# A change to a kernel

A Trainium2 kernel in Tile. Each change is traced through the code before it is run; then its result is given, and at the end why.

## The inputs

From the reference program:

~~~python
D_MODEL = 1024
BATCH = 1
SEQ = 1024
DEPTH = 1
DEC_BATCH = 8
DEC_SEQ = 16
PAST_LEN = 256
CHUNK = 64
EPS = 1e-6
CONV_W = 4
A_WIDTH = D_MODEL // 4
B_WIDTH = D_MODEL // 2
C_WIDTH = D_MODEL - A_WIDTH - B_WIDTH
A_HEADS = 4
A_HEAD_DIM = A_WIDTH // A_HEADS
LRU_C = 8.0
B_HEAD_DIM = 64
B_HEADS = B_WIDTH // B_HEAD_DIM
B_GROUPS = 2
B_HPG = B_HEADS // B_GROUPS
B_STATE = 128
B_CONV_DIM = B_WIDTH + 2 * B_GROUPS * B_STATE
C_HEADS = 4
C_KDIM = C_WIDTH // C_HEADS
C_VDIM = C_WIDTH // C_HEADS
D_FF = ((-(-8 * D_MODEL // 3)) + 255) // 256 * 256
SPLIT_SIZES = (A_WIDTH, A_WIDTH, B_WIDTH, B_CONV_DIM, B_HEADS, C_WIDTH, C_WIDTH, C_WIDTH, C_WIDTH)
SPLIT_IDX = tuple(int(v) for v in np.cumsum(SPLIT_SIZES)[:-1])
IN_COLS = sum(SPLIT_SIZES)
kernel_name = "hymba_rglru_ssd_hgrn2_stream_step"
~~~

The reference program's inputs, by name, type and shape:

~~~text
x_prompt: float32 [1, 1024, 1024]
x_sample: float32 [8, 16, 1024]
state_rglru_conv: float32 [1, 8, 3, 256]
state_rglru_h: float32 [1, 8, 256]
state_ssd_conv: float32 [1, 8, 3, 1024]
state_ssd: float32 [1, 8, 8, 64, 128]
state_hgrn: float32 [1, 8, 4, 64, 64]
norm1_w: float32 [1, 1024]
w_in: float32 [1, 1024, 3080]
rglru_conv_w: float32 [1, 4, 256]
rglru_conv_b: float32 [1, 256]
rglru_wa: float32 [1, 4, 64, 64]
rglru_ba: float32 [1, 256]
rglru_wx: float32 [1, 4, 64, 64]
rglru_bx: float32 [1, 256]
rglru_lambda: float32 [1, 256]
ssd_conv_w: float32 [1, 4, 1024]
ssd_conv_b: float32 [1, 1024]
ssd_dt_bias: float32 [1, 8]
ssd_a_log: float32 [1, 8]
ssd_d: float32 [1, 8]
ssd_norm_w: float32 [1, 512]
hgrn_lb: float32 [1, 256]
hgrn_norm_w: float32 [1, 256]
w_out: float32 [1, 1024, 1024]
norm2_w: float32 [1, 1024]
w_ffn_gate: float32 [1, 1024, 2816]
w_ffn_up: float32 [1, 1024, 2816]
w_ffn_down: float32 [1, 2816, 1024]
final_norm_w: float32 [1024]
~~~

## The kernel

This version passes the check below. Parts that the changes do not touch are left out, as marked.

~~~python
from contextlib import ExitStack
import numpy as np
import concourse.bass as bass
import concourse.tile as tile
from concourse import mybir
from concourse import bacc as _bacc
from concourse._compat import with_exitstack
from concourse.bass_utils import run_bass_kernel_spmd
F32 = mybir.dt.float32
F32R = mybir.dt.float32r
BF16 = mybir.dt.bfloat16
U8 = mybir.dt.uint8
AF = mybir.ActivationFunctionType
ALU = mybir.AluOpType
P = 128
D = 1024
KD = 8
NCHUNK = 3
TPC = 3
CH = TPC * P
NT = NCHUNK * TPC
NTOK = NT * P
NB = 8
DS = 16
DFF = 2816
NF = DFF // P
EPS = 1e-6
NLEV = 7
CORR = [1.0, 1.0 / 3, 1.0 / 5, 1.0 / 7, 1.0 / 9, 1.0 / 11, 1.0 / 13, 1.0 / 15]
V_N1, V_N2, V_CWA, V_CBA, V_BA, V_BX, V_LAM, V_CWB, V_CBB, V_FN = 0, 8, 16, 24, 26, 28, 30, 32, 64, 72
NV = 80
M_UP, M_US, M_BONE, M_SEQ, M_HS, M_RS = 0, 128, 256, 384, 392, 394
NM = 522
POS = [3, 0, 1, 2, 4, 5, 6, 7, 8]
TCARGS = dict(schedule_with_timeline_sim=True)
MPR = 2000
SB = 6
XB = 2
FM = 3
PB = dict(a=2, b=2, c=3, d=1)
TQ = 1
SQ = 1
PRI = 3000
WV = 4
def _consts():
    i = np.arange(P)
    seq = i // DS
    up = (i[:, None] <= i[None, :]).astype(np.float32)
    same = (seq[:, None] == seq[None, :]).astype(np.float32)
    m = np.zeros((P, NM), np.float32)
    m[:, M_UP:M_UP + P] = up
    m[:, M_US:M_US + P] = up * same
    m[:, M_BONE:M_BONE + P] = same
    m[:, M_SEQ:M_SEQ + NB] = seq[:, None] == np.arange(NB)[None, :]
    m[:, M_HS:M_HS + 2] = (i // 64)[:, None] == np.arange(2)[None, :]
    m[:, M_RS:M_RS + P] = i % DS != 0
    lev = np.zeros((P, NLEV, 64), np.float32)
    for li in range(NLEV):
        h = 64 >> li
        t = i.reshape(-1, 2, h)[:, 1].reshape(-1)
        lev[:, li] = (i[:, None] // (2 * h) == t[None, :] // (2 * h)) & ((i[:, None] // h) % 2 == 0)
    return np.concatenate([np.eye(P, dtype=np.float32), np.ones((P, P), np.float32), m], 1), lev
@with_exitstack
def hybrid_step(ctx, tc, xT, xTp, vec, rows, nrow, wch, wtk0, wtk1, wout, wgate, wup, wdown,
# ... lines 65 to 67 left out
    V, S, G, T = nc.vector, nc.scalar, nc.gpsimd, nc.tensor
    dma = nc.sync.dma_start
    cp = ctx.enter_context(tc.tile_pool(name="cp", bufs=1))
    xp = ctx.enter_context(tc.tile_pool(name="xp", bufs=1))
    wp = ctx.enter_context(tc.tile_pool(name="wp", bufs=3))
    io = ctx.enter_context(tc.tile_pool(name="io", bufs=1))
    ps = ctx.enter_context(tc.tile_pool(name="ps", bufs=1, space=bass.MemoryType.PSUM))
    dp = ctx.enter_context(tc.tile_pool(name="dp", bufs=1, space=bass.MemoryType.DRAM))
    ffd = dp.tile([NF, P, NTOK], F32, tag="ffd", name="ffd")
    x1d = dp.tile([P, KD, NTOK], F32, tag="x1d", name="x1d")
    xbcd = dp.tile([NT, P, 8 * P], F32, tag="xbcd", name="xbcd")
    zd = dp.tile([NT, P, 512], F32, tag="zd", name="zd")
    vod = dp.tile([NT, P, 512], F32, tag="vod", name="vod")
    qkbd = dp.tile([NT, P, 6 * P], F32, tag="qkbd", name="qkbd")
    mixd = dp.tile([NCHUNK, P, 2, KD, CH], F32, tag="mixd", name="mixd")
    ad = dp.tile([72, P], F32, tag="acd", name="acd")
    p1 = tc.tile_pool(name="p1", bufs=1)
    cio = cp.tile([P, 2 * P], F32, name="cio")
    vc = cp.tile([P, NV], F32, name="vc")
    cst = cp.tile([P, 4], F32, name="cst")
    V.memset(cst[:, 0:1], -0.5)
    V.memset(cst[:, 1:2], 0.5)
    V.memset(cst[:, 2:3], float(np.exp(1.0)))
    ident, ones = cio[:, 0:P], cio[:, P:2 * P]
    n1 = vc[:, V_N1:V_N1 + 8]
    n2 = vc[:, V_N2:V_N2 + 8]
    fn = vc[:, V_FN:V_FN + 8]
    rstd1 = cp.tile([P, NT], F32, name="rstd1")
    rrow = cp.tile([P, NTOK], F32, name="rrow")
    def bank(tag, name, shape):
        n = int(np.prod(shape))
        t = ps.tile([P, 512], F32, tag=tag, name=name, bufs=PB[tag])
        v = t[:, 0:n]
        if len(shape) == 2:
            v = v.rearrange("p (a b) -> p a b", b=shape[1])
        elif len(shape) == 3:
            v = v.rearrange("p (a b c) -> p a b c", b=shape[1], c=shape[2])
        return v
    def mm(out, lhsT, rhs, start=True, stop=True):
        T.matmul(out, lhsT, rhs, start=start, stop=stop)
    def mm3(out, a, b, start, stop):
        (ah, al), (bh, bl) = a, b
        T.matmul(out, ah, bh, start=start, stop=False)
        T.matmul(out, ah, bl, start=False, stop=False)
        T.matmul(out, al, bh, start=False, stop=stop)
    def feed():
        return tc.high_priority(offset=PRI)
    wcount, pcount, bcount = [0], [0], [0]
    def load_w(src, n, name, spare=False):
        raw = wp.tile([P, 1056], F32, tag="wraw", name=f"wr_{name}", bufs=2)
        if spare:
            hi, lo = [pg.tile([P, 1024], F32R, tag=t, name=f"wx_{t}") for t in ("s1p", "g1")]
        else:
            hi = wp.tile([P, 1056], F32R, tag="whi", name=f"wh_{name}")
            lo = wp.tile([P, 1056], F32R, tag="wlo", name=f"wl_{name}")
        with feed():
            dma(raw[:, 0:n], src)
            S.activation(hi[:, 0:n], raw[:, 0:n], AF.Copy)
            wcount[0] += 1
            e = V if wcount[0] % WV == 0 else G
            e.tensor_tensor(lo[:, 0:n], raw[:, 0:n], hi[:, 0:n].bitcast(F32), ALU.subtract)
        return hi, lo
    def wk(w, k, n):
        return w[0][:, k * n:(k + 1) * n], w[1][:, k * n:(k + 1) * n]
    def powc(out, x, c):
        n = x.shape[1]
        G.tensor_tensor(out, x, cst[:, c:c + 1].to_broadcast([P, n]), ALU.pow)
    def rstd_from(out, ss, n):
        V.tensor_scalar(out, ss, 1.0 / n, EPS, ALU.mult, ALU.add)
        powc(out, out, 0)
    def split(dst_hi, dst_lo, src, eng):
        S.activation(dst_hi, src, AF.Copy)
        eng.tensor_tensor(dst_lo, src, dst_hi.bitcast(F32), ALU.subtract)
    pr = p1.__enter__()
    cm = pr.tile([P, NM], F32, name="cm")
    lev = pr.tile([P, NLEV, 64], U8, name="lev")
    rw = pr.tile([P, 24], F32, name="rw")
    nwr = pr.tile([P, 768], F32, name="nwr")
    wbd = pr.tile([P, 4, P], F32, name="wbd")
# ... lines 147 to 150 left out
    def load_cm():
        if "cm" not in st:
            st["cm"] = dma(cio, cmat[:, 0:2 * P])
    def row_scale(rs, sq, c, name):
        load_cm()
        pc = bank("d", f"pss{name}", [TPC])
        for i in range(TPC):
            for j, x in enumerate(sq):
                mm(pc[:, i:i + 1], x[:, i * P:(i + 1) * P], ones[:, 0:1], j == 0, j == len(sq) - 1)
        rstd_from(rs, pc, D)
        dg = io.tile([P, CH], F32, tag="tq", name=f"dg{name}", bufs=TQ)
        for i in range(TPC):
            V.tensor_scalar(dg[:, i * P:(i + 1) * P], ident, rs[:, i:i + 1], None, ALU.mult)
        pb = bank("d", f"prr{name}", [CH])
        mm(pb, ones, dg)
        V.tensor_copy(rrow[:, c * CH:(c + 1) * CH], pb)
    def add_sq(sq, x, k, name, eng):
        if k == 0:
            S.activation(sq, x, AF.Square)
        else:
            tq = io.tile([P, CH], F32, tag="tq", name=f"tq{name}_{k}", bufs=TQ)
            S.activation(tq, x, AF.Square)
            eng.tensor_tensor(sq, sq, tq, ALU.add)
    def slot(c, name, dt=F32R):
        return xp.tile([P, 2, KD, CH], dt, tag=f"hT{c}", name=name)
    def norm1(c):
        hT = slot(c, f"hT{c}")
        st["hT", c] = hT
        xg = []
        for k in range(0, KD, 3):
            n = min(3, KD - k)
            x = pr.tile([P, 3, CH], F32, tag="S", name=f"xk{c}_{k}", bufs=SB)
            dma(x[:, 0:n, :], xT[c, :, k * CH:(k + n) * CH].rearrange("p (k s) -> p k s", s=CH))
            xg.append(x[:, 0:n, :])
            for j in range(n):
                w = n1[:, k + j:k + j + 1]
                S.activation(hT[:, 0, k + j, :], x[:, j, :], AF.Copy, scale=w)
                V.scalar_tensor_tensor(hT[:, 1, k + j, :], x[:, j, :], w, hT[:, 0, k + j, :].bitcast(F32),
                                       ALU.mult, ALU.subtract)
        for g, x in enumerate(xg):
            S.activation(x, x, AF.Square)
            if g:
                sq = xg[0][:, 0:x.shape[1], :]
                (V if c == 0 else G).tensor_tensor(sq, sq, x, ALU.add)
        row_scale(rstd1[:, c * TPC:(c + 1) * TPC], [xg[0][:, j, :] for j in range(3)], c, f"1{c}")
    def ch_tile(m, name):
        w = st.pop(("w", name), None) or load_w(wch[m], 1024, name)
        for c in range(NCHUNK):
            hT = st["hT", c]
            tg = "a"
            if name[0] in "fq":
                tg = "aabbccc"[pcount[0] % 7]
                pcount[0] += 1
            pm = bank(tg, f"pm{name}_{c}", [CH])
            for k in range(KD):
                mm3(pm, wk(w, k, P), (hT[:, 0, k, :], hT[:, 1, k, :]), k == 0, k == KD - 1)
            yield c, pm
    def tok_piece(w, n, name, ts=range(NT)):
        for t in ts:
            hT, i = st["hT", t // TPC], t % TPC
            pm = bank("a", f"pt{name}_{t}", [n])
            for k in range(KD):
                mm3(pm, (hT[:, 0, k, i * P:(i + 1) * P], hT[:, 1, k, i * P:(i + 1) * P]),
                    wk(w[k // 4], k % 4, n), k == 0, k == KD - 1)
            yield t, pm
    def stile(name, dt=F32):
        return pr.tile([P, NTOK], dt, tag="S", name=name, bufs=SB)
    def plain_tile(m, name):
        out = stile(name)
        for c, pm in ch_tile(m, name):
            cs = slice(c * CH, (c + 1) * CH)
            with feed():
                V.tensor_tensor(out[:, cs], pm, rrow[:, cs], ALU.mult)
        return out
    def conv_tile(m, q, cw, cb, name):
        out = stile(name)
        raw = pr.tile([P, NB * 19 + 3 + 1024], F32, tag="raw", name=f"raw{name}")
        rs = raw[:, 0:NB * 19].rearrange("p (b s) -> p b s", s=19)
        rp = raw[:, NB * 19:]
        G.tensor_copy(rs[:, :, 0:3], cvs[:, q])
        G.memset(rp[:, 0:3], 0.0)
        for c, pm in ch_tile(m, name):
# ... lines 233 to 249 left out
    def mix_a(j):
# ... lines 251 to 253 left out
        t1, t2 = stile(f"a1_{j}"), stile(f"a2_{j}")
# ... lines 255 to 260 left out
        t4, t3 = stile(f"a4_{j}"), stile(f"a3_{j}")
        S.activation(t4, t1, AF.Exp, bias=sp2[:, 2 + j:3 + j], scale=sp2[:, 2 + j:3 + j])
        S.activation(t1, t1, AF.Tanh, bias=sp2[:, j:j + 1], scale=sp2[:, j:j + 1])
# ... lines 264 to 271 left out
        sm = pr.tile([P, NB], F32, tag="sm", name=f"sm{j}")
# ... lines 273 to 285 left out
        S.activation(t4, t4, AF.Tanh, scale=float(np.sqrt(2.0 / np.pi)))
# ... lines 287 to 290 left out
        for hl, v in enumerate((yh, yl)):
            for p, t, n in ((0, 1, 3), (3, 0, 1), (4, 4, 2), (6, 6, 3)):
                dma(mixd[p // TPC, :, hl, j, p % TPC * P:(p % TPC + n) * P], v[:, t * P:(t + n) * P].bitcast(F32))
    def to_tiles(dst, src):
        dma(dst.rearrange("t p s -> p t s"), src.rearrange("p (t s) -> p t s", s=P))
    def proj_f(j):
        f = plain_tile(14 + j, f"f{j}")
        ct, bc = stile(f"ct{j}"), stile(f"bc{j}")
        S.activation(ct, f, AF.Tanh, scale=0.5)
        S.activation(ct, ct, AF.Abs)
        S.activation(ct, ct, AF.Ln, bias=cst[:, 1:2], scale=0.5)
# ... lines 302 to 309 left out
    def proj_q(j):
        q = plain_tile(12 + j, f"q{j}")
        S.activation(q, q, AF.Silu)
        to_tiles(qkbd[:, :, j * P:(j + 1) * P], q)
    def proj_vdt():
        w = [load_w(wtk0[h], 1056, f"t0{h}") for h in range(2)]
        for t, pm in tok_piece(w, 264, "v"):
            r = rstd1[:, t:t + 1]
            sg = pr.tile([P, 256], F32, tag="stg", name=f"vs{t}", bufs=2)
            with feed():
                V.scalar_tensor_tensor(dtr[:, t * 8:t * 8 + 8], pm[:, 0:8], r, dtb, ALU.mult, ALU.add)
                S.activation(sg, pm[:, 8:264], AF.Copy, scale=r)
                dma(vod[t, :, 0:256], sg)
    def proj_gate(w, name, dst, ts=range(NT)):
        for t, pm in tok_piece(w, 256, name, ts):
            sg = pr.tile([P, 256], F32, tag="stg", name=f"gs{name}{t}", bufs=2)
            th = pr.tile([P, 256], F32, tag="th", name=f"th{name}{t}", bufs=2)
            with feed():
                S.activation(sg, pm, AF.Copy, scale=rstd1[:, t:t + 1])
                S.activation(th, sg, AF.Tanh, scale=0.5)
                V.scalar_tensor_tensor(sg, th, 1.0, sg, ALU.add, ALU.mult)
                dma(dst[t], sg)
    def proj_og():
        w = [load_w(wtk1[2, h], 1024, f"t3{h}") for h in range(2)]
        proj_gate(w, "og", vod[:, :, 256:512])
    def proj_z():
        for c in range(NCHUNK):
            for g in range(2):
                w = [load_w(wtk1[g, h], 1024, f"t1{g}{h}{c}") for h in range(2)]
                proj_gate(w, f"z{g}", zd[:, :, g * 256:g * 256 + 256], range(c * TPC, (c + 1) * TPC))
    def proj_xbc():
        for m in range(8):
            x = conv_tile(4 + m, 2 + m, [vc[:, V_CWB + j * 8 + m:V_CWB + j * 8 + m + 1] for j in range(4)],
                          vc[:, V_CBB + m:V_CBB + m + 1], f"b{m}")
            with feed():
                S.activation(x, x, AF.Silu)
            to_tiles(xbcd[:, :, m * P:(m + 1) * P], x)
    def halves(ap, m):
        v = ap.rearrange("p j (b two m) -> p (j b) two m", two=2, m=m)
        return v[:, :, 0, :], v[:, :, 1, :]
    def mix_c(t):
        samp, first = t == 0, t == 1
        qkb = pr.tile([P, 6, P], F32, tag="ld1", name=f"qkb{t}", bufs=2)
        dma(qkb.rearrange("p a s -> p (a s)"), qkbd[t])
        vo = pr.tile([P, 512], F32, tag="ld2", name=f"vo{t}", bufs=2)
# ... lines 355 to 358 left out
        l0 = 3 if samp else 0
        for lg in range(l0, NLEV, 2):
            ls = range(lg, min(lg + 2, NLEV))
            W = pr.tile([P, 2, 2, P], F32, tag="W", name=f"W{t}_{lg}", bufs=2)
# ... lines 363 to 370 left out
            Q = qbd[(lg // 2) % 2]
# ... lines 372 to 387 left out
        qe = pr.tile([P, 2, P], F32, tag="qe", name=f"qe{t}")
        ke = pr.tile([P, 2, P], F32, tag="ke", name=f"ke{t}")
        G.tensor_tensor(qe, q, kk, ALU.mult)
        pd = bank("b", f"pd{t}", [4])
        for j in range(2):
            mm(pd[:, j * 2:j * 2 + 2], qe[:, j, :], hsel)
        d0 = pr.tile([P, 4], F32, tag="d0", name=f"d0{t}")
# ... lines 395 to 397 left out
        ebl = pr.tile([P, 2, nb], F32, tag="ebl", name=f"ebl{t}")
        bv = bt.rearrange("p j (b s) -> p (j b) s", s=w)
# ... lines 400 to 405 left out
        qx = pr.tile([P, 2, P], F32, tag="qx", name=f"qx{t}")
# ... lines 407 to 411 left out
        kt = pr.tile([P, 256], F32, tag="kt", name=f"kt{t}")
        S.activation(kt, pk.rearrange("p a b -> p (a b)"), AF.Copy)
        po = [bank("c", f"po{t}_{r}", [2, 64]) for r in range(2)]
        if samp:
            sc0 = pr.tile([P, 2, NB, 64], F32, tag="S", name="sc0", bufs=SB)
# ... lines 417 to 430 left out
        if samp:
            V.tensor_tensor(sc0.rearrange("p j b v -> p (j b) v"), sc0.rearrange("p j b v -> p (j b) v"),
                            ebl.rearrange("p j b -> p (j b)").unsqueeze(2).to_broadcast([P, 16, 64]), ALU.mult)
            for j in range(2):
                pn = bank("c", f"pnc{j}", [NB, 64])
                for hh in range(2):
                    h = 2 * j + hh
                    for b in range(0, NB, 4):
                        vm = pr.tile([P, 4, 64], F32, tag="th", name=f"vm{h}{b}", bufs=2)
# ... lines 440 to 455 left out
        o = pr.tile([P, 4, 64], F32, tag="oc", name=f"oc{t}")
# ... lines 457 to 461 left out
        ss = pr.tile([P, 1], F32, tag="ssc", name=f"ssc{t}", bufs=2)
# ... lines 463 to 466 left out
        pm = bank("d", f"pmc{t}", [2, P])
        for j in range(2):
            T.transpose(pm[:, j, :], of[:, j * P:(j + 1) * P], ident)
        mo = pr.tile([P, 2, 2, P], F32R, tag="mo", name=f"mo{t}")
# ... lines 471 to 491 left out
    NH = 8 * NT
    def ssd_steps():
# ... lines 494 to 497 left out
        pb = bank("d", "pacs", [2, NH])
# ... lines 499 to 509 left out
        at = pr.tile([NH, P], F32, tag="sm2", name="acT")
        V.tensor_copy(at, pt[0:NH, :])
        dma(ad, at)
        dab = pr.tile([P, NB, 8], F32, tag="oc", name="dab")
# ... lines 514 to 518 left out
    def mix_b(t, last):
        samp, first = t == 0, t == 1
# ... lines 521 to 523 left out
        cs = slice(i * P, (i + 1) * P)
        bcount[0] += 1
        if bcount[0] % 2:
            wk6 = [pr.tile([P, 1024], F32, tag="S", name=f"wb{t}_{j}", bufs=SB) for j in range(6)]
        else:
            wk6 = [st["ws"][:, j, :] for j in range(6)]
        xb = wk6[0].rearrange("p (m s) -> p m s", s=P)
# ... lines 531 to 534 left out
        for g in range(2):
            L = wk6[2][:, g * 512:g * 512 + 512].rearrange("p (h s) -> p h s", s=P)
# ... lines 537 to 554 left out
        for g in range(2):
            L = Lg[g]
# ... lines 557 to 566 left out
        if samp:
            for b in range(NB):
# ... lines 569 to 575 left out
                bm = pr.tile([P, 2, P], F32, tag="ke", name=f"bm{b}")
# ... lines 577 to 596 left out
        py = bank("c", f"py{t}", [8, 64])
# ... lines 598 to 608 left out
        ss = pr.tile([P, 2], F32, tag="ssb", name=f"ssb{t}", bufs=2)
# ... lines 610 to 617 left out
        pm = bank("d", f"pmb{t}", [4, P])
# ... lines 619 to 630 left out
    def mixt(c):
        mT = slot(2 - c, f"mT{c}")
        st["mT", c] = mT
        for hl in range(2):
            for ks in ((0, 2), (6, 8)):
                G.dma_start(mT[:, hl, ks[0]:ks[1], :], mixd[c, :, hl, ks[0]:ks[1], :])
        for hl in range(2):
            G.dma_start(mT[:, hl, 2:6, 0:2 * P], mixd[c, :, hl, 2:6, 0:2 * P])
    def w_out(c):
        mT = st["mT", c]
        cs = slice(c * CH, (c + 1) * CH)
        sq = io.tile([P, CH], F32, tag="sq", name=f"sq2{c}", bufs=SQ)
        for m in range(KD):
            if m % 3 == 0:
                xg = io.tile([P, 1280], F32, tag="xTin", name=f"xr{c}_{m}", bufs=XB)
                n = min(3, KD - m)
                dma(xg[:, 0:n * CH], xTp[c, :, m * CH:(m + n) * CH])
            xr = xg[:, m % 3 * CH:(m % 3 + 1) * CH]
            w = load_w(wout[m], 1024, f"o{m}{c}")
            pm = bank("a", f"pw{c}_{m}", [CH])
            for k in range(KD):
                mm3(pm, wk(w, k, P), (mT[:, 0, k, :], mT[:, 1, k, :]), k == 0, k == KD - 1)
            with feed():
                V.tensor_tensor(xr, xr, pm, ALU.add)
                dma(x1d[:, m, cs], xr)
                add_sq(sq, xr, m, f"2{c}", V)
        r = io.tile([P, TPC], F32, tag="r2", name=f"r2_{c}", bufs=2)
        row_scale(r, [sq], c, f"2{c}")
# ... lines 659 to 663 left out
    levf = pr.tile([P, NLEV, 64], F32, tag="raw", name="levf")
# ... lines 665 to 671 left out
    cvs = pr.tile([P, 10, NB, 3], F32, name="cvs")
    dma(cvs[:, 0:2], sca)
    dma(cvs[:, 2:10], scb)
    cvp = pr.tile([P, 10, 3], F32, name="cvp")
    h0t = pr.tile([P, 2, NB], F32, name="h0t")
    dma(h0t, h0)
    hca = pr.tile([P, 2], F32, name="hca")
    hb = cp.tile([P, 4], F32, name="hb")
    V.tensor_scalar(hb, vc[:, V_BA:V_BA + 4], 0.5, None, ALU.mult)
    spt = pr.tile([P, 4 * NH], F32, name="spt")
    nl = cp.tile([P, 4], F32, name="nl")
    V.tensor_scalar(nl[:, 0:2], vc[:, V_LAM:V_LAM + 2], -1.0, None, ALU.mult)
    softplus(nl[:, 2:4], nl[:, 0:2], spt, 2)
    sp2 = cp.tile([P, 4], F32, name="sp2")
    V.tensor_scalar(sp2[:, 0:2], nl[:, 2:4], 2.0, None, ALU.mult)
    V.tensor_scalar(sp2[:, 2:4], nl[:, 2:4], -4.0, None, ALU.mult)
    arow = cp.tile([P, 8], F32, name="arow")
    G.tensor_tensor(arow, cst[:, 2:3].to_broadcast([P, 8]), rw[:, 8:16], ALU.pow)
    V.tensor_scalar(arow, arow, -1.0, None, ALU.mult)
    Sb = pr.tile([P, 512], F32, name="Sb")
    Sc = pr.tile([P, 2, 64], F32, name="Sc")
    att_c = [pr.tile([P, 4, P], F32, name=f"attc{j}") for j in range(2)]
    for a in att_c:
        G.memset(a, 0.0)
    qbd = [pr.tile([P, 2, 2, 2, 64], F32, name=f"qbd{j}") for j in range(2)]
    for a in qbd:
        G.memset(a, 0.0)
    zw = [pr.tile([P, 2, 240], F32, name=f"zw{j}") for j in range(2)]
    for a in zw:
        G.memset(a, 0.0)
    dtr = pr.tile([P, NH], F32, name="dtr")
    sml = pr.tile([P, 6, NH], F32, name="sml")
    etb = pr.tile([P, NB, 8], F32, name="etb")
# ... lines 705 to 726 left out
    st["ws"] = xp.tile([P, 6, 1024], F32, tag="hT0", name="ws")
    st["s0f"] = xp.tile([P, NB, 512], F32, tag="hT1", name="s0f")
    dma(st["s0f"], s0b)
    for c in range(NCHUNK):
        ts = [POS.index(c * TPC + i) for i in range(TPC)]
        for t in ts:
            if t == ts[-1]:
                mixt(c)
            with tc.high_priority(offset=MPR):
                mix_b(t, t == ts[-1])
        if c == 1:
            w_out(0)
    p1.__exit__(None, None, None)
    w_out(1)
    pg = ctx.enter_context(tc.tile_pool(name="p2", bufs=1))
    BN, BO = (256, 320), (0, 512)
    B0 = [pg.tile([P, 2, 7, 256], F32R, tag=f"b0_{k}", name=f"b0_{k}") for k in range(4)]
    B1 = []
    B11, B21, B22, T1, T4, T2, T3 = range(7)
    def b_part(s, k, hl, lo, n):
        if s == 0:
            return B0[k][:, hl, lo:lo + n, :]
        u = k * 2 + hl
        if lo < 3:
            t, o = (0, u * 3) if u < 5 else (1, 0) if u == 5 else (2, (u - 6) * 3)
        else:
            t, o = (0, 15) if u == 0 else (1, 3 + (u - 1) * 4) if u < 5 else (2, 6 + (u - 5) * 4)
        o += lo - (3 if lo >= 3 else 0)
        return B1[t][:, o * 320:(o + n) * 320].rearrange("p (j s) -> p j s", s=320)
    def build(s):
        n, o = BN[s], BO[s]
        if s == 0:
            x0 = xp.tile([P, 4, 4, 256], F32, tag="hT2", name="x0")
        else:
            B1.extend(xp.tile([P, 19 * 320], F32R, tag=f"hT{j}", name=f"b1_{j}") for j in range(3))
        for k in range(4):
            if s == 0:
                t = x0[:, k]
            else:
                t = (pg if k % 3 == 0 else io).tile([P, 1280], F32, tag=("xb", "xTin", "xTin")[k % 3], name=f"xb{k}",
                                                    bufs=(1, XB, XB)[k % 3])
                t = t.rearrange("p (j s) -> p j s", s=n)
            for j, kk, h in ((0, k, 0), (1, k + 4, 0), (2, k + 4, 1), (3, k, 1)):
                dma(t[:, j, :], x1d[:, kk, o + h * n:o + h * n + n])
                V.scalar_tensor_tensor(t[:, j, :], t[:, j, :], n2[:, kk:kk + 1], rrow[:, o + h * n:o + h * n + n],
                                       ALU.mult, ALU.mult)
            split(b_part(s, k, 0, 0, 3), b_part(s, k, 1, 0, 3), t[:, 0:3, :], V if s else G)
            for d, x, z in ((0, 3, 0), (3, 2, 3), (2, 2, 0), (1, 1, 2)):
                V.tensor_tensor(t[:, d, :], t[:, x, :], t[:, z, :], ALU.subtract)
            split(b_part(s, k, 0, 3, 4), b_part(s, k, 1, 3, 4), t, V)
    def a_parts(w, pair, name, single):
        def pairs(src, nm, eng=G):
            hi = wp.tile([P, 1056], F32R, tag="whi", name=f"ah_{nm}")[:, 0:1024]
            lo = wp.tile([P, 1056], F32R, tag="wlo", name=f"al_{nm}")[:, 0:1024]
            split(hi, lo, src, eng)
            return hi, lo
        with feed():
            ra, rb = [wp.tile([P, 1056], F32, tag="wraw", name=f"wr_{name}{j}", bufs=2)[:, 0:1024] for j in range(2)]
            for j, r in enumerate((ra, rb)):
                dma(r, w[2 * pair + j])
            s1 = pg.tile([P, 512], F32, tag="s1", name=f"s1_{name}")
            s1p = pg.tile([P, 2, 512], F32R, tag="s1p", name=f"s1p_{name}")
            g0 = pairs(ra, f"{name}0")
            V.tensor_tensor(s1, rb[:, 0:512], rb[:, 512:1024], ALU.add)
            V.tensor_tensor(rb[:, 0:512], ra[:, 0:512], rb[:, 0:512], ALU.subtract)
            V.tensor_tensor(ra[:, 0:512], s1, ra[:, 0:512], ALU.subtract)
            V.tensor_tensor(ra[:, 512:1024], ra[:, 512:1024], ra[:, 0:512], ALU.subtract)
            g2 = pairs(ra, f"{name}2")
            g1 = pairs(rb, f"{name}1", V if single else G)
            split(s1p[:, 0, :], s1p[:, 1, :], s1, V)
        def half(g, j):
            return g[0][:, j * 512:j * 512 + 512], g[1][:, j * 512:j * 512 + 512]
        return dict(A11=half(g0, 0), A12=half(g0, 1), S1=(s1p[:, 0, :], s1p[:, 1, :]), S3=half(g1, 0),
                    A22=half(g1, 1), S2=half(g2, 0), S4=half(g2, 1))
    def gate_up(pair, ss, tag):
        gt = {s: pg.tile([P, 2, 2, BN[s]], F32, tag=f"g{s}", name=f"g{s}_{tag}") for s in ss}
        for w, up in ((wgate, False), (wup, True)):
            nm = f"{'gu'[up]}{tag}"
            tm = {}
            for s in ss:
                tm[s] = [pg.tile([P, BN[s]], F32, tag=f"pt{s}{j}", name=f"pt{s}{j}_{nm}") for j in range(3)]
            A = a_parts(w, pair, nm, len(ss) == 1)
            def prod(a, b, s):
                pm = bank("abcabcdc"[pcount[0] % 8], f"p{a}{s}_{nm}", [BN[s]])
                pcount[0] += 1
                for k in range(4):
                    ks = slice(k * P, (k + 1) * P)
                    mm3(pm, (A[a][0][:, ks], A[a][1][:, ks]),
                        (b_part(s, k, 0, b, 1)[:, 0, :], b_part(s, k, 1, b, 1)[:, 0, :]), k == 0, k == 3)
                return pm
            def out(s, i, h, x, pm):
                g, u = gt[s][:, i, h, :], tm[s][0]
                if up:
                    V.tensor_tensor(u, x, pm, ALU.add)
                    G.tensor_tensor(g, g, u, ALU.mult)
                else:
                    V.tensor_tensor(g, x, pm, ALU.add)
                    S.activation(g, g, AF.Silu)
            for sp in ((1,), (0,)) if up and pair == NF // 2 - 1 else (ss,):
                for s in sp:
                    S.activation(tm[s][0], prod("A11", B11, s), AF.Copy)
                for s in sp:
                    V.tensor_tensor(tm[s][1], tm[s][0], prod("S2", T2, s), ALU.add)
                for s in sp:
                    out(s, 0, 0, tm[s][0], prod("A12", B21, s))
                for s in sp:
                    V.tensor_tensor(tm[s][2], tm[s][1], prod("S3", T3, s), ALU.add)
                for s in sp:
                    pm = prod("S1", T1, s)
                    V.tensor_tensor(tm[s][1], tm[s][1], pm, ALU.add)
                    out(s, 1, 1, tm[s][2], pm)
                for s in sp:
                    out(s, 1, 0, tm[s][2], prod("A22", T4, s))
                for s in sp:
                    out(s, 0, 1, tm[s][1], prod("S4", B22, s))
        for s in ss:
            for j in range(2):
                dma(ffd[2 * pair + j, :, BO[s]:BO[s] + 2 * BN[s]], gt[s][:, j].rearrange("p h s -> p (h s)"))
    w_out(2)
    build(0)
    gate_up(0, (0,), "0a")
    build(1)
    gate_up(0, (1,), "0b")
    for pair in range(1, NF // 2):
        gate_up(pair, (0, 1), str(pair))
    e0 = xp.tile([P, 5, NTOK], F32, tag="hT0", name="e0")
    e1 = xp.tile([P, 5, NTOK], F32, tag="hT1", name="e1")
    e2 = xp.tile([P, 2, 2, NTOK], F32R, tag="hT2", name="e2")
    def acc(m, cs):
        return e0[:, m, cs] if m < 5 else e1[:, m - 5, cs]
    def finish(c, sq):
        cs = slice(c * CH, (c + 1) * CH)
        r = io.tile([P, TPC], F32, tag="r2", name=f"r3_{c}", bufs=2)
        row_scale(r, [sq[:, j, :] for j in range(2)], c, f"3{c}")
        for m in range(KD):
            am = acc(m, cs)
            if c == 0 or m % (2 if c == 1 else 3) == 1:
                S.activation(am, am, AF.Copy, scale=fn[:, m:m + 1])
                G.tensor_tensor(am, am, rrow[:, cs], ALU.mult)
            else:
                V.scalar_tensor_tensor(am, am, fn[:, m:m + 1], rrow[:, cs], ALU.mult, ALU.mult)
            dma(y[c, :, m, :], am)
    sqs = []
    for i in range(NF // 2 - 1):
        final = i == NF // 2 - 2
        ff, wds = [], []
        for f in range(2 * i, 2 * i + (4 if final else 2)):
            j = f % 2
            fr = e1[:, 3 + j, :]
            if f // 2 % 3 == 0:
                fv = e2[:, j]
            else:
                fv = pg.tile([P, 2, NTOK], F32R, tag=f"b0_{f // 2 % 3 * 2 - 2 + j}", name=f"ff{f}")
            with feed():
                dma(fr, ffd[f])
                split(fv[:, 0, :], fv[:, 1, :], fr, G)
            ff.append(fv)
            wds.append(load_w(wdown[f], 1024, f"d{f}", f == NF - 1))
        if i == 0:
            for c in range(NCHUNK):
                cs = slice(c * CH, (c + 1) * CH)
                dma(e0[:, :, cs], x1d[:, 0:5, cs])
                dma(e1[:, 0:3, cs], x1d[:, 5:8, cs])
        for c in range(NCHUNK):
            cs = slice(c * CH, (c + 1) * CH)
            if final:
                sq = pg.tile([P, KD, CH], F32, tag=f"b0_{(2, 3, 2)[c]}", name=f"sq3{c}")
                sqs.append(sq)
            for m in range(KD):
                if final and c and m == FM:
                    finish(c - 1, sqs[c - 1])
                am = acc(m, cs)
                pd = bank("abcabcdc"[pcount[0] % 8], f"pdn{i}_{c}_{m}", [CH])
                pcount[0] += 1
                for j in range(len(ff)):
                    mm3(pd, wk(wds[j], m, P), (ff[j][:, 0, cs], ff[j][:, 1, cs]), j == 0, j == len(ff) - 1)
                with feed():
                    V.tensor_tensor(am, am, pd, ALU.add)
                    if final:
                        S.activation(sq[:, m, :], am, AF.Square)
                        if m > 1:
                            (V, G)[m % 2].tensor_tensor(sq[:, m % 2, :], sq[:, m % 2, :], sq[:, m, :], ALU.add)
    finish(NCHUNK - 1, sqs[-1])
def _lay(i):
    a = {k: np.ascontiguousarray(np.asarray(v)) for k, v in i.items()}
    cc = np.concatenate
    def vecs(*xs):
        return cc([np.asarray(x).reshape(-1, P) for x in xs], 0).T
    xs = a["x_sample"].reshape(1, P, D)
    xtok = cc([xs, a["x_prompt"].reshape(8, P, D)], 0)
    xT, xTp = [v.reshape(NCHUNK, CH, KD, P).transpose(0, 3, 2, 1).reshape(NCHUNK, P, KD * CH)
               for v in (xtok, xtok[np.argsort(POS)])]
    w = a["w_in"][0]
    def cht(w, c0, n):
        return w[:, c0:c0 + n].reshape(KD, P, n // P, P).transpose(2, 1, 0, 3).reshape(n // P, P, KD * P)
    def tok(w):
        n = w.shape[1]
        return w.reshape(2, 4, P, n).transpose(0, 2, 1, 3).reshape(2, P, 4 * n)
    wch = cc([cht(w, 0, 512), cht(w, 1024, 1024), cht(w, 2056, 512)], 0)
    wtk0 = tok(cc([w[:, 2048:2056], w[:, 2568:2824]], 1))
    wtk1 = np.stack([tok(w[:, 512:768]), tok(w[:, 768:1024]), tok(w[:, 2824:3080])])
    wo = a["w_out"][0]
    wout = cht(wo, 0, D)
    vec = vecs(a["norm1_w"], a["norm2_w"], a["rglru_conv_w"], a["rglru_conv_b"], a["rglru_ba"], a["rglru_bx"],
               a["rglru_lambda"], a["ssd_conv_w"], a["ssd_conv_b"], a["final_norm_w"])
    rows = cc([a["ssd_dt_bias"], a["ssd_a_log"], a["ssd_d"]], 1)
    nrow = cc([a["ssd_norm_w"], a["hgrn_norm_w"]], 1)
    wabd = np.stack([a["rglru_wa"][0].reshape(2, P, 64), a["rglru_wx"][0].reshape(2, P, 64)])
    wabd = wabd.reshape(4, P, 64).transpose(1, 0, 2)
    sca = a["state_rglru_conv"][0].reshape(NB, 3, 2, P).transpose(3, 2, 0, 1)
    scb = a["state_ssd_conv"][0].reshape(NB, 3, 8, P).transpose(3, 2, 0, 1)
    h0 = a["state_rglru_h"][0].reshape(NB, 2, P).transpose(2, 1, 0)
    s0b = a["state_ssd"][0].reshape(NB, 512, P).transpose(2, 0, 1)
    s0c = a["state_hgrn"][0].reshape(NB, 2, P, 64).transpose(2, 1, 0, 3)
    cmat, clev = _consts()
    return [xT, xTp, vec, rows, nrow, wch, wtk0, wtk1, wout,
            cht(a["w_ffn_gate"][0], 0, DFF), cht(a["w_ffn_up"][0], 0, DFF), a["w_ffn_down"][0].reshape(NF, P, D),
            wabd, sca, scb, h0, s0b, s0c, cmat, clev]
_OUTS = [(NCHUNK, P, KD, CH), (P, 2, 3), (P, 2), (P, 8, 3), (P, 512), (P, 2, 64),
         (P, 2, NB, 3), (P, 2, NB), (P, 8, NB, 3), (P, NB, 512), (P, 2, NB, 64)]
def _unlay(o):
    yy, pca, ph, pcb, psb, psc, sca, sh, scb, ssb, ssc = o
    yy = yy.transpose(0, 3, 2, 1).reshape(NT, P, D)[POS].reshape(NTOK, D)
    return (yy[P:].reshape(1, 1024, D), yy[:P].reshape(NB, DS, D),
            pca.transpose(2, 1, 0).reshape(1, 1, 3, 256), ph.T.reshape(1, 1, 256),
            pcb.transpose(2, 1, 0).reshape(1, 1, 3, 1024), psb.T.reshape(1, 1, 8, 64, 128),
            psc.transpose(1, 0, 2).reshape(1, 1, 4, 64, 64),
            sca.transpose(2, 3, 1, 0).reshape(1, NB, 3, 256), sh.transpose(2, 1, 0).reshape(1, NB, 256),
            scb.transpose(2, 3, 1, 0).reshape(1, NB, 3, 1024),
            ssb.transpose(1, 2, 0).reshape(1, NB, 8, 64, 128),
            ssc.transpose(2, 1, 0, 3).reshape(1, NB, 4, 64, 64))
def kernel(**inputs):
    arrays = [np.ascontiguousarray(x) for x in _lay(inputs)]
    nc = _bacc.Bacc("TRN2", target_bir_lowering=False, num_devices=1)
    feed, aps = {}, []
    for j, x in enumerate(arrays):
        name = f"in_{j}_dram"
        feed[name] = x
        aps.append(nc.dram_tensor(name, x.shape, mybir.dt.from_np(x.dtype), kind="ExternalInput").ap())
    outs = []
    for j, s in enumerate(_OUTS):
        outs.append(nc.dram_tensor(f"out_{j}_dram", s, F32, kind="ExternalOutput").ap())
    with tile.TileContext(nc, **TCARGS) as tc:
        hybrid_step(tc, *aps, *outs)
    r = run_bass_kernel_spmd(nc, [feed], core_ids=[0]).results[0]
    return tuple(np.ascontiguousarray(v) for v in _unlay([np.asarray(r[f"out_{j}_dram"]) for j in range(len(_OUTS))]))
~~~

## The check

Each version is built for the chip and then run in the instruction-level simulator with its race detector on. The run must end, and the outputs must be finite and agree with the reference within bounds. A version can fail by a data race, a semaphore race, a deadlock, NaN or inf, wrong values, a read of memory that it has not written, or a refusal by the build. The simulator fills memory that was never written with NaN and refuses most reads of bytes that still belong to an earlier tile. Tile gives a tile its slot at its first write; tiles of one tag take their slots in the order in which the code first writes them, while other ready work may be reordered; a deadlock over slots is found when the kernel is built. The race detector takes semaphore waits and drains, with what follows from them, as order. Queue order serves between TensorE's matmuls and transposes, except in the row-tile case below; on another engine it does not order a compute instruction's write after an earlier compute instruction's read, whatever the distance. It also counts as data races, when nothing orders them, two engines on one PSUM bank and 32-partition quadrant, reads included; two matmuls from different row tiles of one tiling mode into one bank and quadrant; and two Pool instructions in which different Q7 cores both read or both write the same 16 partitions, the cores being counted from each operand's start partition. A wait on an engine's compute instruction covers its earlier compute instructions. Most reads of SBUF or PSUM bytes last written under another tensor's name are refused, padding included.

## Change 1, to the kernel above

~~~diff
--- before.py
+++ after.py
@@ -73,7 +73,7 @@
     io = ctx.enter_context(tc.tile_pool(name="io", bufs=1))
     ps = ctx.enter_context(tc.tile_pool(name="ps", bufs=1, space=bass.MemoryType.PSUM))
     dp = ctx.enter_context(tc.tile_pool(name="dp", bufs=1, space=bass.MemoryType.DRAM))
-    ffd = dp.tile([NF, P, NTOK], F32, tag="ffd", name="ffd")
+    ffd = dp.tile([NF // 2, P, 7 * NTOK // 2], F32, tag="ffd", name="ffd")
     x1d = dp.tile([P, KD, NTOK], F32, tag="x1d", name="x1d")
     xbcd = dp.tile([NT, P, 8 * P], F32, tag="xbcd", name="xbcd")
     zd = dp.tile([NT, P, 512], F32, tag="zd", name="zd")
@@ -840,8 +840,16 @@
                 for s in sp:
                     out(s, 0, 1, tm[s][1], prod("S4", B22, s))
         for s in ss:
-            for j in range(2):
-                dma(ffd[2 * pair + j, :, BO[s]:BO[s] + 2 * BN[s]], gt[s][:, j].rearrange("p h s -> p (h s)"))
+            n, o = BN[s], 7 * BO[s] // 2
+            b11, b12, b21, b22 = [gt[s][:, i, h, :] for i in range(2) for h in range(2)]
+            t1, t2, t3 = tm[s]
+            V.tensor_tensor(t1, b12, b11, ALU.subtract)
+            V.tensor_tensor(t3, b22, b12, ALU.subtract)
+            V.tensor_tensor(t2, b22, t1, ALU.subtract)
+            V.tensor_tensor(b12, b21, t2, ALU.subtract)
+            dma(ffd[pair, :, o:o + 4 * n], gt[s].rearrange("p i h s -> p (i h s)"))
+            for j in range(3):
+                dma(ffd[pair, :, o + (4 + j) * n:o + (5 + j) * n], tm[s][j])
     w_out(2)
     build(0)
     gate_up(0, (0,), "0a")
@@ -849,64 +857,169 @@
     gate_up(0, (1,), "0b")
     for pair in range(1, NF // 2):
         gate_up(pair, (0, 1), str(pair))
-    e0 = xp.tile([P, 5, NTOK], F32, tag="hT0", name="e0")
-    e1 = xp.tile([P, 5, NTOK], F32, tag="hT1", name="e1")
-    e2 = xp.tile([P, 2, 2, NTOK], F32R, tag="hT2", name="e2")
-    def acc(m, cs):
-        return e0[:, m, cs] if m < 5 else e1[:, m - 5, cs]
-    def finish(c, sq):
-        cs = slice(c * CH, (c + 1) * CH)
-        r = io.tile([P, TPC], F32, tag="r2", name=f"r3_{c}", bufs=2)
-        row_scale(r, [sq[:, j, :] for j in range(2)], c, f"3{c}")
-        for m in range(KD):
-            am = acc(m, cs)
-            if c == 0 or m % (2 if c == 1 else 3) == 1:
-                S.activation(am, am, AF.Copy, scale=fn[:, m:m + 1])
-                G.tensor_tensor(am, am, rrow[:, cs], ALU.mult)
+    E = [xp.tile([P, 6144], F32R, tag=f"hT{j}", name=f"e{j}") for j in range(3)]
+    AS = [pg.tile([P, 3584], F32R, tag=f"b0_{k}", name=f"as{k}") for k in range(4)]
+    GRP = [(0,)] + [(f, f + 1) for f in range(1, NF // 2, 2)]
+    D11, DT4, D21, D22, DT1, DT2, DT3 = range(7)
+    A11, A12, A22, S2, S4, S1, S3 = range(7)
+    def a_view(g, mp):
+        nf = len(GRP[g])
+        if g == 0:
+            v = (E[2][:, 3584:5376], AS[3][:, 0:1792], AS[3][:, 1792:3584], AS[2][:, 0:1792])[mp]
+        else:
+            v = AS[mp]
+        return v.rearrange("p (a f o s) -> p a f o s", a=2, f=nf, s=P)
+    def b_pieces(s, j):
+        n = BN[s]
+        if s == 1 or j == 0:
+            v = E[j if s else 2][:, 0:14 * n].rearrange("p (a o s) -> p a o s", a=2, s=n)
+            return [(0, v[:, 0, 0:4], v[:, 1, 0:4]), (4, v[:, 0, 4:7], v[:, 1, 4:7])]
+        hi = E[2][:, 3584:5376].rearrange("p (o s) -> p o s", s=n)
+        l0 = E[1][:, 4480:6016].rearrange("p (o s) -> p o s", s=n)
+        l1 = E[2][:, 5376:5632].rearrange("p (o s) -> p o s", s=n)
+        return [(0, hi[:, 0:4], l0[:, 0:4]), (4, hi[:, 4:6], l0[:, 4:6]), (6, hi[:, 6:7], l1)]
+    def prep_b(g, s):
+        n, o = BN[s], 7 * BO[s] // 2
+        with feed():
+            for j, f in enumerate(GRP[g]):
+                for q, hi, lo in b_pieces(s, j):
+                    m = hi.shape[1]
+                    src = ffd[f, :, o + q * n:o + (q + m) * n].rearrange("p (o s) -> p o s", s=n)
+                    dma(lo, src.bitcast(F32R))
+                for q, hi, lo in b_pieces(s, j):
+                    S.activation(hi, lo.bitcast(F32), AF.Copy)
+                    (V if g == 0 and q else G).tensor_tensor(lo, lo.bitcast(F32), hi.bitcast(F32), ALU.subtract)
+    def prep_a(g, mp):
+        fs = GRP[g]
+        t = io.tile([P, 1280], F32, tag="xTin", name=f"wd{g}_{mp}", bufs=XB)[:, 0:512 * len(fs)]
+        v = a_view(g, mp)
+        with feed():
+            dma(t, wdown[mp, :, fs[0] * 512:(fs[0] + len(fs)) * 512])
+            t = t.rearrange("p (f q s) -> p f q s", q=4, s=P)
+            split(v[:, 0, :, 0:3], v[:, 1, :, 0:3], t[:, :, 0:3], G)
+            V.tensor_tensor(t[:, :, 2], t[:, :, 3], t[:, :, 2], ALU.add)
+            V.tensor_tensor(t[:, :, 3], t[:, :, 0], t[:, :, 3], ALU.subtract)
+            V.tensor_tensor(t[:, :, 0], t[:, :, 2], t[:, :, 0], ALU.subtract)
+            V.tensor_tensor(t[:, :, 1], t[:, :, 1], t[:, :, 0], ALU.subtract)
+            split(v[:, 0, :, 3:7], v[:, 1, :, 3:7], t, V)
+    acc = {}
+    def acc_slots():
+        u = {0: [], 1: []}
+        for tag, n in (("whi", 3), ("wlo", 3), ("wraw", 2)):
+            for j in range(n):
+                t = wp.tile([P, 1056], F32, tag=tag, name=f"ac_{tag}{j}", **(dict(bufs=2) if tag == "wraw" else {}))
+                u[1] += [t[:, i * 320:(i + 1) * 320] for i in range(3)]
+        for tag, w, n in (("s1", 512, 2), ("s1p", 1024, 4), ("xb", 1280, 5), ("g0", 1024, 4), ("g1", 1280, 5),
+                          ("pt00", 256, 1), ("pt01", 256, 1), ("pt02", 256, 1), ("pt10", 320, 1)):
+            t = pg.tile([P, w], F32, tag=tag, name=f"ac_{tag}")
+            u[0] += [t[:, i * 256:(i + 1) * 256] for i in range(n)]
+        for s in range(2):
+            for mp in range(4):
+                for a in range(6):
+                    acc[s, mp, a] = u[s][mp * 6 + a]
+    C11, U2, W7, Y5, C12, C21 = range(6)
+    def products(g, s, mp):
+        nf = len(GRP[g])
+        first, final = g == 0, g == len(GRP) - 1
+        av = a_view(g, mp)
+        bv = []
+        for j in range(nf):
+            ops = {}
+            for q, hi, lo in b_pieces(s, j):
+                for i in range(hi.shape[1]):
+                    ops[q + i] = (hi[:, i], lo[:, i])
+            bv.append(ops)
+        c11, u2, w7, y5, c12, c21 = [acc[s, mp, a] for a in range(6)]
+        def prod(a, b):
+            pm = bank("abcabcdc"[pcount[0] % 8], f"pd{g}_{s}{mp}{a}", [BN[s]])
+            pcount[0] += 1
+            for j in range(nf):
+                mm3(pm, (av[:, 0, j, a], av[:, 1, j, a]), bv[j][b], j == 0, j == nf - 1)
+            return pm
+        def add(x, pm, new=None):
+            with feed():
+                if first and new is not None:
+                    if new is S:
+                        S.activation(x, pm, AF.Copy)
+                    else:
+                        V.tensor_copy(x, pm)
+                else:
+                    V.tensor_tensor(x, x, pm, ALU.add)
+        if final:
+            n = BN[s]
+            xr = io.tile([P, 1280], F32, tag="xTin", name=f"xr3{s}{mp}", bufs=XB)[:, 0:4 * n]
+            xr = xr.rearrange("p (i h s) -> p i h s", i=2, h=2)
+            dma(xr, x1d[:, 2 * mp:2 * mp + 2, BO[s]:BO[s] + 2 * n].rearrange("p i (h s) -> p i h s", h=2))
+            G.tensor_tensor(c12, c12, xr[:, 0, 1], ALU.add)
+            G.tensor_tensor(c21, c21, xr[:, 1, 0], ALU.add)
+            G.tensor_tensor(c11, c11, xr[:, 0, 0], ALU.add)
+        pm = prod(A11, D11)
+        add(c11, pm, S)
+        add(u2, pm, V)
+        add(u2, prod(S2, DT2))
+        add(y5, prod(S1, DT1), S)
+        if final:
+            with feed():
+                G.tensor_tensor(xr[:, 1, 1], xr[:, 1, 1], y5, ALU.add)
+                V.tensor_tensor(y5, y5, u2, ALU.add)
+                V.tensor_tensor(c12, c12, y5, ALU.add)
+                V.tensor_tensor(w7, w7, u2, ALU.add)
+        add(c12, prod(S4, D22), V)
+        add(w7, prod(S3, DT3), S)
+        if final:
+            with feed():
+                V.tensor_tensor(c21, c21, w7, ALU.add)
+                V.tensor_tensor(w7, w7, xr[:, 1, 1], ALU.add)
+        add(c21, prod(A22, DT4), V)
+        add(c11, prod(A12, D21))
+    def squares(s, mp):
+        with feed():
+            for h in (1, 0):
+                for i in range(2):
+                    x = acc[s, mp, ((C11, C12), (C21, W7))[i][h]]
+                    sq = acc[s, 0, (U2, Y5)[h]]
+                    if mp == 0 and i == 0:
+                        S.activation(sq, x, AF.Square)
+                    else:
+                        t = io.tile([P, CH], F32, tag=("tq", "sq")[h], name=f"t3{s}{mp}{h}{i}")[:, 0:BN[s]]
+                        S.activation(t, x, AF.Square)
+                        V.tensor_tensor(sq, sq, t, ALU.add)
+    def finish(s):
+        n = BN[s]
+        with feed():
+            for h in (1, 0):
+                cs = slice(BO[s] + h * n, BO[s] + h * n + n)
+                pb = bank("d", f"pf{s}{h}", [n])
+                mm(pb, ones, acc[s, 0, (U2, Y5)[h]])
+                r = rrow[:, cs]
+                V.tensor_scalar(r, pb, 1.0 / D, EPS, ALU.mult, ALU.add)
+                powc(r, r, 0)
+                for m in range(KD):
+                    x = acc[s, m // 2, ((C11, C12), (C21, W7))[m % 2][h]]
+                    if m % 3 == 1:
+                        S.activation(x, x, AF.Copy, scale=fn[:, m:m + 1])
+                        G.tensor_tensor(x, x, r, ALU.mult)
+                    else:
+                        V.scalar_tensor_tensor(x, x, fn[:, m:m + 1], r, ALU.mult, ALU.mult)
+                    dma(y[:, m, cs], x)
+    prep_b(0, 1)
+    for mp in range(4):
+        prep_a(0, mp)
+    acc_slots()
+    prep_b(0, 0)
+    for g in range(len(GRP)):
+        final = g == len(GRP) - 1
+        for s in (1, 0):
+            for mp in range(4):
+                products(g, s, mp)
+                if final:
+                    squares(s, mp)
+                elif s == 0:
+                    prep_a(g + 1, mp)
+            if final:
+                finish(s)
             else:
-                V.scalar_tensor_tensor(am, am, fn[:, m:m + 1], rrow[:, cs], ALU.mult, ALU.mult)
-            dma(y[c, :, m, :], am)
-    sqs = []
-    for i in range(NF // 2 - 1):
-        final = i == NF // 2 - 2
-        ff, wds = [], []
-        for f in range(2 * i, 2 * i + (4 if final else 2)):
-            j = f % 2
-            fr = e1[:, 3 + j, :]
-            if f // 2 % 3 == 0:
-                fv = e2[:, j]
-            else:
-                fv = pg.tile([P, 2, NTOK], F32R, tag=f"b0_{f // 2 % 3 * 2 - 2 + j}", name=f"ff{f}")
-            with feed():
-                dma(fr, ffd[f])
-                split(fv[:, 0, :], fv[:, 1, :], fr, G)
-            ff.append(fv)
-            wds.append(load_w(wdown[f], 1024, f"d{f}", f == NF - 1))
-        if i == 0:
-            for c in range(NCHUNK):
-                cs = slice(c * CH, (c + 1) * CH)
-                dma(e0[:, :, cs], x1d[:, 0:5, cs])
-                dma(e1[:, 0:3, cs], x1d[:, 5:8, cs])
-        for c in range(NCHUNK):
-            cs = slice(c * CH, (c + 1) * CH)
-            if final:
-                sq = pg.tile([P, KD, CH], F32, tag=f"b0_{(2, 3, 2)[c]}", name=f"sq3{c}")
-                sqs.append(sq)
-            for m in range(KD):
-                if final and c and m == FM:
-                    finish(c - 1, sqs[c - 1])
-                am = acc(m, cs)
-                pd = bank("abcabcdc"[pcount[0] % 8], f"pdn{i}_{c}_{m}", [CH])
-                pcount[0] += 1
-                for j in range(len(ff)):
-                    mm3(pd, wk(wds[j], m, P), (ff[j][:, 0, cs], ff[j][:, 1, cs]), j == 0, j == len(ff) - 1)
-                with feed():
-                    V.tensor_tensor(am, am, pd, ALU.add)
-                    if final:
-                        S.activation(sq[:, m, :], am, AF.Square)
-                        if m > 1:
-                            (V, G)[m % 2].tensor_tensor(sq[:, m % 2, :], sq[:, m % 2, :], sq[:, m, :], ALU.add)
-    finish(NCHUNK - 1, sqs[-1])
+                prep_b(g + 1, s)
 def _lay(i):
     a = {k: np.ascontiguousarray(np.asarray(v)) for k, v in i.items()}
     cc = np.concatenate
@@ -938,15 +1051,17 @@
     h0 = a["state_rglru_h"][0].reshape(NB, 2, P).transpose(2, 1, 0)
     s0b = a["state_ssd"][0].reshape(NB, 512, P).transpose(2, 0, 1)
     s0c = a["state_hgrn"][0].reshape(NB, 2, P, 64).transpose(2, 1, 0, 3)
+    wd = a["w_ffn_down"][0].reshape(NF // 2, 2, P, 4, 2, P).transpose(3, 2, 0, 4, 1, 5)
+    wd = wd.reshape(4, P, NF // 2, 4, P)[:, :, :, [0, 1, 3, 2]].reshape(4, P, NF // 2 * 512)
     cmat, clev = _consts()
     return [xT, xTp, vec, rows, nrow, wch, wtk0, wtk1, wout,
-            cht(a["w_ffn_gate"][0], 0, DFF), cht(a["w_ffn_up"][0], 0, DFF), a["w_ffn_down"][0].reshape(NF, P, D),
+            cht(a["w_ffn_gate"][0], 0, DFF), cht(a["w_ffn_up"][0], 0, DFF), wd,
             wabd, sca, scb, h0, s0b, s0c, cmat, clev]
-_OUTS = [(NCHUNK, P, KD, CH), (P, 2, 3), (P, 2), (P, 8, 3), (P, 512), (P, 2, 64),
+_OUTS = [(P, KD, NTOK), (P, 2, 3), (P, 2), (P, 8, 3), (P, 512), (P, 2, 64),
          (P, 2, NB, 3), (P, 2, NB), (P, 8, NB, 3), (P, NB, 512), (P, 2, NB, 64)]
 def _unlay(o):
     yy, pca, ph, pcb, psb, psc, sca, sh, scb, ssb, ssc = o
-    yy = yy.transpose(0, 3, 2, 1).reshape(NT, P, D)[POS].reshape(NTOK, D)
+    yy = yy.transpose(2, 1, 0).reshape(NT, P, D)[POS].reshape(NTOK, D)
     return (yy[P:].reshape(1, 1024, D), yy[:P].reshape(NB, DS, D),
             pca.transpose(2, 1, 0).reshape(1, 1, 3, 256), ph.T.reshape(1, 1, 256),
             pcb.transpose(2, 1, 0).reshape(1, 1, 3, 1024), psb.T.reshape(1, 1, 8, 64, 128),
~~~

### Trace

1. Hunks in order.
- `ffd` becomes `[11, P, 4032]`.
- The tail of `gate_up` forms t1, t2, t3 in `tm[s]`, overwrites `b12` in `gt[s]`, and stores seven blocks per `s`.
- New F32R tiles: `E` (tags `hT0..2`, 6144 wide) and `AS` (tags `b0_0..3`, 3584 wide), viewed through `a_view` and `b_pieces`.
- `prep_b` loads `ffd` into the `lo` views with `dma` and splits in place. `prep_a` loads `wdown` through tag `xTin`.
- `acc_slots` takes 48 accumulators from tags of `wp` and `pg`.
- `products`, `squares` and `finish` use PSUM tags a to d, tags `xTin`, `tq`, `sq`, plus `rrow` and `y`.
- The driver loop runs g = 0..5, s = 1 then 0, mp = 0..3.
- Host side: the layout of `wd`, `_OUTS[0]` and `_unlay`.

2. Do the `ffd` ranges fit? For s=0, n=256 and o=0, so columns 0..1792. For s=1, n=320 and o=7·512/2=1792, so columns 1792..4032. The width is 7·1152/2=4032. The ranges are disjoint and every column is written. The stored order is b11, (b21−t2), b21, b22, t1, t2, t3, which matches `D11, DT4, D21, D22, DT1, DT2, DT3`. `b12` is read for t1 and t3 before it is overwritten, and these are tracked accesses of one tile.

3. Do tag sizes grow? `hT` held 2·8·384·4 = 24576 B and `E` is 6144·4 = 24576 B. `b0_k` held 2·7·256 = 3584 elements, equal to `AS`. The accumulator tiles are 1056 (`whi`, `wlo`, `wraw`), 512 (`s1`), 1024 (`s1p`, `g0`), 1280 (`xb`, `g1` = 2·2·320), 256 and 320. Each equals its tag's present size, so SBUF use is unchanged.

4. Do the views inside `E` overlap?
- s=1: `E[j][:, 0:4480]`, j = 0, 1.
- s=0, j=0: `E[2][:, 0:3584]`.
- s=0, j=1: hi is `E[2][:, 3584:5376]`, l0 is `E[1][:, 4480:6016]`, l1 is `E[2][:, 5376:5632]`.
All are disjoint and below 6144. `a_view(0, 0)` shares `E[2][:, 3584:5376]`, but `prep_b(1, 0)` writes there only after the mp loop of g=0, s=0 has ended, so the order is right.

5. Is the load in `prep_b` legal? The line is `dma(lo, src.bitcast(F32R))`. `dma = nc.sync.dma_start`, so it is issued from SP and uses HWDGE. `lo` is a view of `E`, declared `F32R`, with no bitcast on the destination. The Trainium skill, "DMA: Bandwidth & Descriptors", states that a float32r source is read as float32, so a float32r destination always casts. It also states that a cast during DMA is SWDGE only (GpSimd) and that this is enforced at build time. The bitcast on `src` therefore does not remove the cast. The printed loads of the kernel agree with this. `load_w` and `a_parts` load into F32 `wraw` tiles through `dma`. The load into an F32R tile in `mixt` is written `G.dma_start(mT[...], mixd[...])`. The first new call, `prep_b(0, 1)`, has q=0 and lo = `E[0]` view `v[:, 1, 0:4]`, and it puts a casting DMA on the SP queue. Finding: the build refuses this instruction.

6. Are the A operands of g=0 alive until their last read? `a_view(0, mp)` gives mp0 `E[2][3584:5376]`, mp1 `AS[3][0:1792]`, mp2 `AS[3][1792:3584]`, mp3 `AS[2][0:1792]`. For g≥1 it is all of `AS[mp]`. The loop at g=0, s=0 runs as follows.
- mp=0: products, then `prep_a(1, 0)` writes `AS[0]`, unused so far.
- mp=1: products, then `prep_a(1, 1)` writes `AS[1]`, also free.
- mp=2: products read `AS[3]`, then `prep_a(1, 2)` writes all of `AS[2]`. The a=0 half, columns 0..1792, receives the hi parts for pairs 1 and 2.
- mp=3: `products(0, 0, 3)` reads `AS[2][:, 0:1792]` as hi and lo of pair 0, mp 3.
Tile orders this as written, a read after a write under the same name, so neither a race nor a stale read is flagged. The matmuls take the wrong weights. Output rows m=6,7 for tokens 0..511 get a wrong pair-0 term, finite and large, and the final norm spreads it to the other rows. This is a second fault, met only at run time. For g≥1, `prep_a(g+1, mp)` follows the last read of `AS[mp]`, which is sound.

7. Does the algebra hold? The `wd` quarters are i·2+kh, reordered by `[0, 1, 3, 2]` to A11, A12, A22, A21. Then t2=A21+A22=S1, t3=A11−A21=S3, t0=S1−A11=S2, t1=A12−S2=S4. Slots 3..6 receive S2, S4, S1, S3 as the names list them. In the final group:
- c11 = A11·B11 + A12·B21 + xr00.
- u2 = A11·B11 + S2·T2.
- c12 = S4·B22 + y5 + u2 + xr01.
- w7 = S3·T3 + u2.
- c21 = w7 + A22·(b21−t2) + xr10.
- `W7` ends as w7 + xr11 + y5, with y5 added into `xr[:, 1, 1]` before `y5` takes u2.
This is the Winograd form with the sign folded into DT4, and it is correct.

8. Is each accumulator written before it is read, and are there enough slots? u[1] has (3+3+2)·3 = 24 entries and u[0] has 2+4+5+4+5+1+1+1+1 = 24. At g=0 each of the six gets a copy first (`new` is S or V). The two calls without `new`, on `u2` and `c11`, follow those copies. `whi` and `wlo` have three slots for three tiles, and `wraw` has two for two. Their earlier owners end with `gate_up`, and nothing later allocates those tags. `xTin` tiles are read and released within `prep_a` or `products`, two slots in rotation. No cycle over slots arises.

9. Two engines on one bank? `add(c11, pm, S)` and `add(u2, pm, V)` read the same `pm` on ScalarE and VectorE at g=0. Both access one PSUM tile, and Tile serializes same-bank pairs of two engines within a tensor. Each `prod` opens its own bank with `start` on j=0, and n ≤ 320 ≤ 512. No GpSimd operand lies in PSUM: `powc` works on `rrow`.

10. `squares` and `finish`. `sq` reuses `acc[s, 0, U2]` and `acc[s, 0, Y5]` after `products(5, s, 0)` has consumed them. `mm(pb, ones, sq)` puts the sum on every partition. `rrow[:, cs]` and `y[:, m, cs]` cover 0..512 and 512..1152. `transpose(2, 1, 0)` yields tokens × (k, p), the same order as before.

11. Weighing. The lines left out touch none of this. Two faults hold on every schedule. Step 5 is met while the kernel is built, at the first `prep_b`, before any instruction runs. Step 6 needs a run and would show as finite wrong values. The forecast is a refusal by the build of the SP-issued DMA into a float32r destination. Should that DMA be accepted, the overwrite of `AS[2]` would still fail the comparison with the reference.

Verdict before the run: the build refuses it (chance of passing: 3 in 100).

### Result

The version was refused by the build.

~~~text
ValueError: only gpsimd can initiate dmas that cast (dtypes that differ, or float32r to float32r), but attempted to cast in_=AP(tensor=Tile(name='ffd_72', shape=VecI64([11, 128, 4032]), dtype=dt.float32r, base_partition=0, manual_sbuf_range=None, manual_base_name=None, donated_from=None), offset=1792, ap=[[4032, 128], [320, 4], [1, 320]], const_val=None, runtime_checks=(), dep_tracking_offset=None) to out=AP(tensor=Tile(name='e0_11649', shape=VecI64([128, 6144]), dtype=dt.float32r, base_partition=0, manual_sbuf_range=None, manual_base_name=None, donated_from=None), offset=2240, ap=[[6144, 128], [320, 4], [1, 320]], const_val=None, runtime_checks=(), dep_tracking_offset=None)
  line 1085, in kernel: hybrid_step(tc, *aps, *outs)
  line 1005, in hybrid_step: prep_b(0, 1)
  line 888, in prep_b: dma(lo, src.bitcast(F32R))
~~~

## Trying a fix

Step 5 found it: the message names `e0` at offset=2240, the `lo` half of `prep_b(0, 1)`, and source offset=1792, both float32r, at line 888. Viewing the destination as F32 removes the cast and keeps full precision. Step 6's `AS[2]` overwrite is mended by moving pair 0's views.

~~~diff
--- before.py
+++ after.py
@@ -866,5 +866,5 @@
         nf = len(GRP[g])
         if g == 0:
-            v = (E[2][:, 3584:5376], AS[3][:, 0:1792], AS[3][:, 1792:3584], AS[2][:, 0:1792])[mp]
+            v = (E[2][:, 3584:5376], AS[2][:, 0:1792], AS[3][:, 0:1792], AS[3][:, 1792:3584])[mp]
         else:
             v = AS[mp]
@@ -886,5 +886,5 @@
                     m = hi.shape[1]
                     src = ffd[f, :, o + q * n:o + (q + m) * n].rearrange("p (o s) -> p o s", s=n)
-                    dma(lo, src.bitcast(F32R))
+                    dma(lo.bitcast(F32), src)
                 for q, hi, lo in b_pieces(s, j):
                     S.activation(hi, lo.bitcast(F32), AF.Copy)
~~~

Both DMA sides are now float32, and the subtraction rewrites `lo` as F32R before any matmul. `prep_a(1, 2)` overwrites `AS[2]` after `products(0, 0, 1)`, its last reader; `prep_a(1, 3)` overwrites `AS[3]` after `products(0, 0, 3)`. No bytes are added. The remaining risk is a build rule on F32 writers of memory that matmuls read as F32R, or a fault in the long new tail that the refusal hid. Passing is likelier than not. Chance of passing: 72 in 100.

The patched version passed the check.

The run confirms that the F32 view of `lo` is accepted and that the whole version passes; it was not run on a chip. The patch cures the cast and adds no wait for it. Moving pair 0's views mends step 6's overwrite, yet no run tested that hunk alone. No part of the change is given up. For the overwrite, delaying `prep_a(1, 2)` until `products(0, 0, 3)` would also serve.

## Why change 1 failed

The rule is the message's own: only gpsimd may start a DMA that casts, and float32r to float32r counts as a cast. In the lines printed of the version before the change, `dma` loaded only into F32 tiles, and the loads into the F32R tiles of `mixt` used `G.dma_start`.

Step 6's fault has its own rule: waits between tracked accesses keep the program's order, so they cannot save weights that the program overwrites before their last read.

On a chip. The build refuses this version, so no program exists and nothing reaches a chip.

The trace in hindsight. The forecast was right, and step 5 decided it by the real cause. The result settles that the bitcast on `src` does not remove the cast. Step 6's overwrite of `AS[2]` follows from the printed code, but it was never run: the patched version moves the views in the same try. Steps 7 to 10 were not run on the refused version; the patched version's pass bears out the algebra, the slots and the PSUM use. Step 11's claim that the left-out lines touch none of this rested on unseen lines, and the refusal did not depend on it.

To carry over. When a change loads straight into a tile declared `F32R`, check which engine issues the DMA: a float32r destination counts as a cast even with the source bitcast to `F32R`, and only GpSimd may issue it. With an F32 source and the destination viewed as F32, as in the patch, there is no cast, and the cast rule does not keep SP from issuing the DMA.
